# A change to a kernel

A Trainium2 kernel in Tile for eight cores. Each change is traced through the code before it is run; then its result is given, and at the end why.

## The inputs

From the reference program:

~~~python
D_MODEL = 1024
BATCH = 1
SEQ = 1024
DEPTH = 2
GROUP_WIDTH = D_MODEL // 2
D_MIX = 3 * GROUP_WIDTH
BLOCK = 128
RMS_EPS = 1e-6
NEG_INF = -1e30
MLA_HEADS = 8
MLA_NOPE_DIM = 64
MLA_ROPE_DIM = 32
MLA_QK_DIM = MLA_NOPE_DIM + MLA_ROPE_DIM
MLA_V_DIM = 64
MLA_Q_LORA = 256
MLA_KV_LORA = 128
ROPE_THETA = 10000.0
CONV_DIM = GROUP_WIDTH
CONV_WIDTH = 3
SWA_HEADS = 8
SWA_KV_HEADS = 2
SWA_GROUP = SWA_HEADS // SWA_KV_HEADS
SWA_HEAD_DIM = 64
SWA_WINDOW = 128
IN_SPLITS = (
    MLA_Q_LORA, MLA_KV_LORA, MLA_ROPE_DIM, GROUP_WIDTH,
    CONV_DIM, CONV_DIM, CONV_DIM, GROUP_WIDTH,
    SWA_HEADS * SWA_HEAD_DIM, SWA_KV_HEADS * SWA_HEAD_DIM,
    SWA_KV_HEADS * SWA_HEAD_DIM, GROUP_WIDTH,
)
IN_COLS = sum(IN_SPLITS)
kernel_name = "hymba_mla_shortconv_swa_hybrid"
_drawn_inputs = setup_float32
def setup_float32(seed: int = 0) -> dict:
    key = jax.random.key(0)
    ks = jax.random.split(key, 14)
    f32 = jnp.float32
    def nrm(k, shape, scale):
        return jax.random.normal(k, shape, f32) * scale
    def gain(k, n):
        return 1.0 + 0.02 * jax.random.normal(k, (DEPTH, n), f32)
    return {
        "x": jax.random.normal(ks[0], (BATCH, SEQ, D_MODEL), f32),
        "norm_g": gain(ks[1], D_MODEL),
        "w_in": nrm(ks[2], (DEPTH, D_MODEL, IN_COLS), D_MODEL ** -0.5),
        "mla_q_a_norm": gain(ks[3], MLA_Q_LORA),
        "mla_w_qb": nrm(ks[4], (DEPTH, MLA_Q_LORA, MLA_HEADS * MLA_QK_DIM), MLA_Q_LORA ** -0.5),
        "mla_kv_a_norm": gain(ks[5], MLA_KV_LORA),
        "mla_w_kvb": nrm(ks[6], (DEPTH, MLA_KV_LORA, MLA_HEADS * (MLA_NOPE_DIM + MLA_V_DIM)), MLA_KV_LORA ** -0.5),
        "mla_q_norm": gain(ks[7], MLA_QK_DIM),
        "mla_k_norm": gain(ks[8], MLA_QK_DIM),
        "conv_w": nrm(ks[9], (DEPTH, CONV_WIDTH, CONV_DIM), CONV_WIDTH ** -0.5),
        "swa_q_norm": gain(ks[10], SWA_HEAD_DIM),
        "swa_k_norm": gain(ks[11], SWA_HEAD_DIM),
        "swa_sinks": nrm(ks[12], (DEPTH, SWA_HEADS), 0.5),
        "w_out": nrm(ks[13], (DEPTH, D_MIX, D_MODEL), D_MIX ** -0.5),
    }
def setup_float32(seed=0):
    import zlib
    import numpy as np
    out = dict(_drawn_inputs(seed))
    spreads = {}
    factors = {'norm_g': 2.693,
     'mla_q_a_norm': 8.0,
     'mla_kv_a_norm': 8.0,
     'mla_q_norm': 8.0,
     'mla_k_norm': 8.0,
     'swa_q_norm': 8.0,
     'swa_k_norm': 8.0,
     'swa_sinks': 200.0}
    for name, (base, spread) in spreads.items():
        noise = np.random.default_rng([zlib.crc32(name.encode()), seed]).standard_normal(out[name].shape)
        drawn = base * np.exp(spread * noise) if base else spread * noise
        out[name] = __import__('jax').numpy.asarray(drawn.astype(out[name].dtype))
    for name, factor in factors.items():
        out[name] = (out[name] * factor).astype(out[name].dtype)
    return out
def setup_inputs():
    return {k: jnp.asarray(v).astype(jnp.bfloat16) for k, v in setup_float32(0).items()}
~~~

## The kernel

This version passes the check below. Parts that the changes do not touch are left out, as marked.

~~~python
import numpy as np
import ml_dtypes
import concourse.bass as bass
import concourse.tile as tile
from concourse import mybir
from concourse.libnrt import PhysicalAddress, get_dma_mask_from_physical, logical_to_physical_core_id
from concourse.kernels.custom_comms.operand import DstId, remote_transfer
A = mybir.AluOpType
F = mybir.ActivationFunctionType
BF = mybir.dt.bfloat16
H = mybir.dt.float16
F32 = mybir.dt.float32
X = mybir.AxisListType.X
POOL = mybir.EngineType.Pool
GROUPS = [list(range(8))]
# ... lines 16 to 20 left out
def _tables():
# ... lines 22 to 29 left out
    t["c128"] = np.concatenate([eye, blk, m, m.T], axis=1).astype(bf16)
# ... lines 31 to 34 left out
    bias = np.zeros((4, 128, 4, 256), np.float32)
    for first in range(2):
        for p in range(2):
            for s in range(4):
                h = (s % 2) * 2 + s // 2
                v = valid & ((kk >= 128) | (first == 0))
                bias[first * 2 + p, :, s] = np.where(v, -slopes[p * 4 + h] * dist, NEG)
    t["bias"] = bias.reshape(4 * 128, 1024).astype(bf16)
# ... lines 43 to 46 left out
    t["rope"] = np.concatenate([co, co, -si, si, flag], axis=1).astype(np.float32)
# ... lines 48 to 50 left out
def kernel(tc, ins, outs):
    nc = tc.nc
    T = _tables()
    D = {n: nc.inline_tensor(v, name="tab_" + n) for n, v in T.items()}
    out = outs[0][0]
    x_in = ins["x"][0]
    w_in, w_out = ins["w_in"], ins["w_out"]
    pid = nc.sync.partition_id()
    par = pid % 2
    vpid = nc.vector.partition_id()
    from contextlib import ExitStack
    with ExitStack() as es:
        cp = es.enter_context(tc.sbuf_pool(name="const", bufs=1))
        wp = es.enter_context(tc.sbuf_pool(name="w", bufs=1))
        ap_ = es.enter_context(tc.sbuf_pool(name="act", bufs=1))
        sp = es.enter_context(tc.sbuf_pool(name="small", bufs=2))
        pp = es.enter_context(tc.psum_pool(name="ps", bufs=1))
        nc.scalar.preload_act_table_set("natural_log_exp_and_others")
        def psF(shape, dt=F32):
            return pp.tile(shape, dt, name="psF", tag="F", bufs=8)
        x_bf = ap_.tile([128, 1024], BF, name="x_bf")
        nc.sync.dma_start(out=x_bf[:], in_=x_in)
        gx = cp.tile([128, 2, 1024], BF, name="gx")
        nc.scalar.dma_start(out=gx[:, 0, :], in_=ins["norm_g"][0:1, :].to_broadcast([128, 1024]))
        S_ = K()
        S_.ga = cp.tile([128, 6], BF, name="ga")
        nc.scalar.dma_start(out=S_.ga[:, 0:4], in_=ins["mla_q_a_norm"].rearrange("l (c p) -> p (l c)", p=128))
        nc.scalar.dma_start(out=S_.ga[:, 4:6], in_=ins["mla_kv_a_norm"].rearrange("l p -> p l"))
        c128 = cp.tile([128, 4, 128], BF, name="c128")
        nc.scalar.dma_start(out=c128[:].rearrange("p a b -> p (a b)"), in_=D["c128"][:, :])
# ... lines 81 to 85 left out
        onec = cp.tile([128, 1], BF, name="onec")
        nc.vector.memset(onec[:], 1.0)
        rope = cp.tile([128, 65], F32, name="rope")
        flag = rope[:, 64:65]
        bias = [cp.tile([128, 4, 256], BF, name=f"bias{b}") for b in range(2)]
        W = [K(), K()]
        prev_dma = []
        def wload(out, in_, eng=None):
            d = (eng or nc.sync).dma_start(out=out, in_=in_)
            if len(prev_dma) >= 4:
                tc.add_manual_dep(d.ins, prev_dma[-4].ins.name,
# ... lines 97 to 100 left out
        def load_weights(l, part):
            w = W[l]
            win = w_in[l].rearrange("(k p) n -> p k n", p=128)
            if part == 0:
                w.lat = wp.tile([128, 8, 416], BF, name=f"wlat{l}")
                w.qb = wp.tile([128, 2, 768], BF, name=f"wqb{l}")
                w.kvb = wp.tile([128, 1024], BF, name=f"wkvb{l}")
                for i in range(4):
                    wload(w.lat[:, 2 * i:2 * i + 2], win[:, 2 * i:2 * i + 2, 0:416])
                wload(w.kvb[:], ins["mla_w_kvb"][l])
                wload(w.qb[:], ins["mla_w_qb"][l].rearrange("(k p) n -> p k n", p=128))
            elif part == 1:
                w.sq = wp.tile([128, 8, 256], BF, name=f"wsq{l}", tag="wsq")
                w.skv = wp.tile([128, 8, 2, 64], BF, name=f"wskv{l}", tag="wskv")
                w.sg = wp.tile([128, 8, 256], BF, name=f"wsg{l}", tag="wsg")
                w.c = wp.tile([128, 8, 4, 256], BF, name=f"wc{l}", tag="wc")
                w.gm = wp.tile([128, 8, 512], BF, name=f"wgm{l}", tag="wgm", bufs=1)
                def half(dst, col):
                    for i in range(2):
                        wload(dst[:, 4 * i:4 * i + 4], win[:, 4 * i:4 * i + 4, bass.ds(col + par * 256, 256)])
                def ld_gm():
                    for i in range(4):
                        wload(w.gm[:, 2 * i:2 * i + 2], win[:, 2 * i:2 * i + 2, 416:928])
# ... lines 124 to 131 stand in the diff
                ld_gm()
                half(w.c[:, :, 3, :], 928 + 3 * 512)
                half(w.c[:, :, 1, :], 928 + 512)
            else:
                w.o = wp.tile([128, 8, 1024], BF, name=f"wo{l}", tag="wo", bufs=2)
                wo = w_out[l].rearrange("(c p) n -> p c n", p=128)
                wod = w_out[l].rearrange("(c q p) n -> p c q n", p=128, q=2)
                for i in range(2):
                    for q in range(2):
# ... lines 141 to 147 stand in the diff
            S_.gc = cp.tile([64, 2, 2], BF, name="gc")
# ... lines 149 to 167 stand in the diff
            nc.vector.tensor_copy(out=gaf[:, :, 2], in_=S_.ga[:, 4:6])
            for l in range(2):
                W[l].glf = gaf[:, l, :]
        def prep_small():
            sc = float(96 ** -0.5)
            g = nc.gpsimd
            cc, ss_ = rope[:, 0:32], rope[:, 32:64]
            gqf = cp.tile([128, 2, 32], F32, name="gqf")
            g.tensor_scalar(out=gqf[:], in0=S_.gq[:], scalar1=sc, scalar2=None, op0=A.mult)
            T4 = cp.tile([128, 2, 4, 32], F32, name="T4")
            for l in range(2):
                for i, src in ((0, gqf), (2, S_.gk)):
# ... lines 180 to 185 stand in the diff
            g.tensor_scalar(out=gcf[:], in0=S_.gc[:, :, 0], scalar1=sc, scalar2=None, op0=A.mult)
            g.tensor_tensor(out=gcol[0:64, :], in0=gcf[:], in1=S_.gc[:, :, 1], op=A.mult)
            gsw = cp.tile([128, 2], F32, name="gsw_")
            g.tensor_scalar(out=gsw[:], in0=S_.gs[:, :, 0], scalar1=0.125, scalar2=None, op0=A.mult)
            gsw2 = cp.tile([128, 2], F32, name="gsw2")
            g.tensor_tensor(out=gsw2[:], in0=gsw[:], in1=S_.gs[:, :, 1], op=A.mult)
            nsink = cp.tile([128, 2, 4], F32, name="nsink")
            for l in range(2):
                g.tensor_scalar(out=nsink[:, l, :].rearrange("p (h m) -> p h m", h=2),
                                in0=S_.sink[:, l, :].rearrange("p (m h) -> p h m", h=2), scalar1=-1.0, scalar2=None,
                                op0=A.mult)
            cwf = cp.tile([128, 2, 2, 3], F32, name="cwf")
# ... lines 198 to 204 stand in the diff
                w.cwf = cwf[:, l]
        def prep_diag(l):
            w = W[l]
            w.dg = cp.tile([128, 2, 3, 128], H, name=f"dg{l}")
            for m in range(2):
                for j in range(3):
                    nc.gpsimd.tensor_scalar(out=w.dg[:, m, j, :], in0=ident16[:], scalar1=w.cwf[:, m, j:j + 1],
                                            scalar2=None, op0=A.mult)
        def load_bias():
            bidx = (7 - pid) // 6
            nc.sync.dma_start(out=bias[1][:].rearrange("p a b -> p (a b)"), in_=D["bias"][bass.ds(par * 128, 128), :])
# ... lines 216 to 223 stand in the diff
        load_weights(1, 0)
        load_weights(1, 1)
        load_weights(1, 2)
        def rsqrt(out_, in_, scale, bias_ap):
            t = sp.tile(list(in_.shape), F32, name="rs_t", tag=f"rs{in_.shape[-1]}")
            nc.scalar.activation(out=t[:], in_=in_, func=F.Ln, bias=bias_ap, scale=scale)
            nc.scalar.activation(out=out_, in_=t[:], func=F.Exp, scale=-0.5)
        def arms():
            for arm in tc.SwitchCoreId([POOL], n=512):
                me = arm.logical % 8
                base = arm.logical - me
# ... lines 235 to 237 left out
                yield me, target, arm
# ... lines 239 to 242 left out
        def pair_send(name, dst, dst_slot, src_of):
            with tc.collective(replica_groups=GROUPS, shared_outs=[dst[:]], sems=1, stream="pair",
                               alternate_barrier_sems=True) as cc:
                for me, target, arm in arms():
                    tr = []
                    for d in range(2):
                        pa, mask = target((me & ~1) | d)
                        mask &= 0x00FF if d == (me & 1) else 0xFF00
                        assert mask.bit_count() == 8
                        tr.append(remote_transfer(dst_ids=[DstId(rid=pa.rid, pnc=pa.pnc)], dma_engine_mask=mask,
                                                  remote_sem=cc.sems[0].sem, src=src_of(d), dst=dst_slot(me & 1)))
                    cc.remote_dma_fused(tr)
                cc.wait_inc(cc.sems[0], 16, acquire=[dst[:]], expected_ns=2500)
        def one_send(dst, src, to, stream, wide=False):
            with tc.collective(replica_groups=GROUPS, shared_outs=[dst[:]], sems=1, stream=stream,
                               alternate_barrier_sems=True) as cc:
                for me, target, arm in arms():
                    pa, mask = target(to(me))
                    assert not wide or mask.bit_count() == 16
                    cc.remote_dma_fused([remote_transfer(
                        dst_ids=[DstId(rid=pa.rid, pnc=pa.pnc)], dma_engine_mask=mask if wide else low8(mask),
                        remote_sem=cc.sems[0].sem, src=src[:], dst=dst[:])])
                cc.wait_inc(cc.sems[0], 16 if wide else 8, acquire=[dst[:]], expected_ns=2500)
        def chip(dst, src, **pat):
            with tc.collective(replica_groups=GROUPS, shared_outs=[dst[:]], sems=1, stream="chip",
# ... lines 268 to 284 stand in the diff
        nc.vector.memset(kTm[96:97, :], 1.0)
        tpar = nc.tensor.partition_id() % 2
# ... lines 287 to 293 stand in the diff
            t = ap_.tile(shape, F32, name="gt", tag="gt", bufs=1)
            nc.scalar.activation(out=t[:], in_=xc[:], func=F.Exp, scale=-1.0)
            nc.scalar.activation(out=t[:], in_=t[:], func=F.Ln, bias=1.0)
            s = ap_.tile(shape, H, name="gs16", tag="gs16", bufs=1)
            nc.scalar.activation(out=s[:], in_=t[:], func=F.Exp, scale=-1.0)
            return s
        def gate_c(xc, s, shape, name):
            g = ap_.tile(shape, H, name=name, tag=name)
            nc.vector.tensor_tensor(out=g[:], in0=xc[:], in1=s[:], op=A.mult)
            return g
        warm = cp.tile([128, 512], H, name="warm")
        nc.vector.memset(warm[:], 0.0)
        def heat(n):
            pw = psF([128, 512])
# ... lines 308 to 327 stand in the diff
            nc.vector.tensor_scalar(out=hr[0][:], in0=xgf[:, 0:512], scalar1=r[:], scalar2=None, op0=A.mult)
            nc.scalar.activation(out=hr[1][:], in_=xgf[:, 512:1024], func=F.Copy, scale=r[:])
            hown = ap_.tile([128, 8, 128], H, name="hown", tag="hown")
            for n in range(2):
                pt = psF([128, 4, 128], H)
# ... lines 333 to 343 left out
            else:
                xg = wp.tile([128, 8, 2, 512], BF, name="xg", tag="wo", bufs=2)
            pl = psF([128, 3, 128])
            pm = psF([128, 64])
# ... lines 348 to 356 left out
            lsq = ap_.tile([128, 3, 128], BF, name="lsq", tag="lsq")
            nc.scalar.activation(out=lsq[:], in_=pl[:], func=F.Square)
            lat = ap_.tile([128, 3, 128], H, name="lat", tag="lat")
            for m in (2, 0, 1):
                nc.vector.tensor_scalar(out=lat[:, m, :], in0=pl[:, m, :], scalar1=w.glf[:, m:m + 1], scalar2=None,
                                        op0=A.mult)
# ... lines 363 to 368 stand in the diff
            pkvs = [psF([128, 4, 128]) for n in range(2)]
            for n in range(2):
                nc.tensor.matmul(pkvs[n][:], lhsT=lat[:, 2, :], rhs=w.kvb[:, n * 512:(n + 1) * 512],
                                 start=True, stop=True)
            pqs = []
            for n in range(2):
                pq = psF([128, 4, 96])
                for m in range(2):
# ... lines 377 to 382 stand in the diff
            nc.vector.tensor_scalar(out=eq[:], in0=mkr[:, 32:33], scalar1=EPS / 256, scalar2=EPS * EPS, op0=A.mult,
                                    op1=A.add)
            rkv = sp.tile([128, 1], F32, name="rkv")
            rsqrt(rkv[:], mkr[:, 33:34], 1.0 / 128, epst[:])
            kr2 = sp.tile([128, 32], F32, name="kr2")
            skr = sp.tile([128, 1], F32, name="skr")
            nc.scalar.activation(out=kr2[:], in_=mkr[:, 0:32], func=F.Square, accum_out=skr[:])
            sqk = ap_.tile([128, 8, 64], F32, name="sqk", tag="sqk")
            for n in range(2):
                nc.scalar.activation(out=sqk[:, 4 * n:4 * n + 4], in_=pkvs[n][:, :, 0:64], func=F.Square, scale=rkv[:])
            sqq = ap_.tile([128, 8, 96], F32, name="sqq", tag="sqq")
            for n in range(2):
                nc.scalar.activation(out=sqq[:, 4 * n:4 * n + 4], in_=pqs[n][:], func=F.Square)
            for n in range(2):
                nc.scalar.activation(out=qkv_s[:, 4 * n:4 * n + 4, 192:256], in_=pkvs[n][:, :, 64:128], func=F.Copy,
                                     scale=rkv[:])
            kt = sp.tile([128, 32], F32, name="kt")
            ku = sp.tile([128, 32], F32, name="ku")
            nc.vector.tensor_tensor(out=kt[:], in0=mkr[:, 0:32], in1=w.k1, op=A.mult)
            nc.vector.tensor_tensor(out=ku[:, 0:16], in0=mkr[:, 16:32], in1=w.k2[:, 0:16], op=A.mult)
            nc.vector.tensor_tensor(out=ku[:, 16:32], in0=mkr[:, 0:16], in1=w.k2[:, 16:32], op=A.mult)
            nc.vector.tensor_tensor(out=kt[:], in0=kt[:], in1=ku[:], op=A.add)
            ek = sp.tile([128, 1], F32, name="ek")
            nc.vector.tensor_scalar(out=ek[:], in0=skr[:], scalar1=1.0 / 96, scalar2=EPS, op0=A.mult, op1=A.add)
            q1 = ap_.tile([128, 8, 32], F32, name="q1", tag="q1")
            q2 = ap_.tile([128, 8, 32], F32, name="q2", tag="q2")
            st = sp.tile([128, 16], F32, name="st")
            def qrope(n):
                hs = slice(4 * n, 4 * n + 4)
                nc.vector.tensor_tensor(out=q1[:, hs], in0=pqs[n][:, :, 64:96],
                                        in1=w.t1.unsqueeze(1).to_broadcast([128, 4, 32]), op=A.mult)
                nc.vector.tensor_tensor(out=q2[:, hs, 0:16], in0=pqs[n][:, :, 80:96],
                                        in1=w.t2[:, 0:16].unsqueeze(1).to_broadcast([128, 4, 16]), op=A.mult)
                nc.vector.tensor_tensor(out=q2[:, hs, 16:32], in0=pqs[n][:, :, 64:80],
                                        in1=w.t2[:, 16:32].unsqueeze(1).to_broadcast([128, 4, 16]), op=A.mult)
            qrope(0)
            nc.vector.tensor_reduce(out=st[:, 8:16], in_=sqk[:], axis=X, op=A.add)
            rk = sp.tile([128, 8], F32, name="rk")
            rsqrt(rk[:], st[:, 8:16], 1.0 / 96, ek[:])
            qrope(1)
            nc.vector.tensor_reduce(out=st[:, 0:8], in_=sqq[:], axis=X, op=A.add)
            rq = sp.tile([128, 8], F32, name="rq")
            rsqrt(rq[:], st[:, 0:8], 1.0 / 96, eq[:])
            rkk = sp.tile([128, 8], F32, name="rkk")
            nc.vector.tensor_scalar(out=rkk[:], in0=rk[:], scalar1=rkv[:], scalar2=None, op0=A.mult)
            for n in range(2):
                hs = slice(4 * n, 4 * n + 4)
                nc.vector.tensor_tensor(out=qkv_s[:, hs, 96:160], in0=pkvs[n][:, :, 0:64],
                                        in1=rkk[:, hs].unsqueeze(2).to_broadcast([128, 4, 64]), op=A.mult)
            nc.vector.tensor_tensor(out=qkv_s[:, :, 160:192], in0=kt[:].unsqueeze(1).to_broadcast([128, 8, 32]),
                                    in1=rk[:].unsqueeze(2).to_broadcast([128, 8, 32]), op=A.mult)
            nc.vector.tensor_tensor(out=q1[:], in0=q1[:], in1=q2[:], op=A.add)
            for n in range(2):
                hs = slice(4 * n, 4 * n + 4)
                nc.vector.tensor_tensor(out=qkv_s[:, hs, 0:64], in0=pqs[n][:, :, 0:64],
                                        in1=rq[:, hs].unsqueeze(2).to_broadcast([128, 4, 64]), op=A.mult)
            nc.vector.tensor_tensor(out=qkv_s[:, :, 64:96], in0=q1[:],
                                    in1=rq[:].unsqueeze(2).to_broadcast([128, 8, 32]), op=A.mult)
            qkv = ap_.tile([128, 8, 258], H, name="qkv", tag="qkv")
            chip(qkv, qkv_s, rearrange="R p S f -> S p R f")
            def proj_mm(pc, wt, ms=(0, 1)):
                for m in ms:
                    for k in range(8):
                        nc.tensor.matmul(pc[:, m], lhsT=wt[:, k, m * 128:(m + 1) * 128], rhs=h2[:, :, k, :],
                                         start=(k == 0), stop=(k == 7))
            def ptile():
                return psF([128, 2, 2, 128])
            def fl(pc):
                return pc[:].rearrange("p m b c -> p m (b c)")
            yoc = ap_.tile([128, 2, 2, 128], BF, name="yoc", tag="yoc")
            yos = ap_.tile([128, 2, 2, 128], H, name="yos", tag="yos")
            SW = {}
            def swa1(b):
                nms = sp.tile([128, 4], F32, name="nms")
                pss = [psF([128, 2, 256]) for i in range(2)]
                for i in range(2):
                    nc.tensor.matmul(pss[i][:], lhsT=ident, rhs=bias[b][:, 2 * i:2 * i + 2, :], start=True, stop=False)
# ... lines 460 to 464 left out
                for i in range(2):
                    ps = pss[i]
                    nc.vector.tensor_reduce(out=nms[:, 2 * i:2 * i + 2], in_=ps[:], axis=X, op=A.max, negate=True)
                nc.vector.tensor_tensor(out=nms[:], in0=nms[:], in1=w.nsink, op=A.min)
                tmp = sp.tile([128, 4], F32, name="tmps")
                nc.vector.tensor_tensor(out=tmp[:], in0=nms[:], in1=w.nsink, op=A.subtract)
                SW[b] = (pss, nms, tmp)
            def swaexp(b):
                pss, nms, tmp = SW[b]
                ls = sp.tile([128, 4], F32, name="ls")
                p = ap_.tile([128, 4, 256], H, name="pswa", tag="pswa")
                for hh in range(4):
                    nc.scalar.activation(out=p[:, hh, :], in_=pss[hh // 2][:, hh % 2, :], func=F.Exp,
                                         bias=nms[:, hh:hh + 1], accum_out=ls[:, hh:hh + 1])
                es_ = sp.tile([128, 4], F32, name="es_")
                nc.scalar.activation(out=es_[:], in_=tmp[:], func=F.Exp)
                SW[b] = (p, ls, es_)
            def swa1b(b):
                p, ls, es_ = SW[b]
                nc.vector.tensor_tensor(out=ls[:], in0=ls[:], in1=es_[:], op=A.add)
                rls = sp.tile([128, 4], F32, name="rls")
                nc.vector.reciprocal(out=rls[:], in_=ls[:])
                dl = ap_.tile([128, 4, 128], H, name="dl", tag="dl")
                for s in range(4):
                    nc.vector.tensor_scalar(out=dl[:, s, :], in0=ident16[:], scalar1=rls[:, s:s + 1], scalar2=None,
                                            op0=A.mult)
                SW[b] = (p, dl)
            def swa2(b):
                p, dl = SW[b]
                pTs_ = ap_.tile([128, 8, 128], H, name="pTs_", tag="pTs_")
                for g in range(2):
                    pt = psF([128, 4, 128])
# ... lines 497 to 504 left out
            def swa3(b):
                pTs_ = SW[b]
                po = psF([128, 2, 128])
                for hi in range(2):
                    for m in range(2):
                        for kb in range(2):
                            nc.tensor.matmul(po[64 * hi:64 * hi + 64, m, :], lhsT=vS[:, b + kb, :],
                                             rhs=pTs_[:, 2 * (2 * hi + m) + kb, :], start=(kb == 0), stop=(kb == 1))
                SW[b] = po
            def swa4(b):
# ... lines 515 to 520 stand in the diff
                                 rhs=h2[:, :, k, :], start=(k == 0), stop=(k == 7))
            ssk = ap_.tile([64, 256], BF, name="ssk", tag="ssk")
            nc.scalar.activation(out=ssk[:], in_=pk[0:64, 0:256], func=F.Square)
            pv = psF([128, 2, 64])
            for b in range(2):
# ... lines 526 to 529 left out
            ha = ap_.tile([128, 196], H, name="ha", tag="ha")
            vS = ap_.tile([128, 3, 64], H, name="vS", tag="vS")
            nc.scalar.copy(out=vS[:, 1:3, :], in_=pv[:])
            nc.scalar.copy(out=ha[:, 128:192], in_=pv[:, 1, :])
# ... lines 534 to 536 left out
            for hf in range(2):
                nc.vector.tensor_tensor(out=kT[64 * hf:64 * hf + 64, 128:384], in0=pk[0:64, 0:256], in1=rsk[:],
                                        op=A.mult)
            nc.vector.tensor_copy(out=ha[:, 0:128], in_=kT[:, 256:384])
            psq = ptile()
            proj_mm(psq, w.sq)
            ssq = ap_.tile([128, 2, 256], BF, name="ssq", tag="ssq")
            nc.scalar.activation(out=ssq[:], in_=fl(psq), func=F.Square)
            U = ap_.tile([128, 2, 260], H, name="U", tag="U")
            pc2 = ptile()
            proj_mm(pc2, w.c[:, :, 2, :])
            pmq = psF([128, 2, 256])
            nc.tensor.matmul(pmq[:], lhsT=blk, rhs=ssq[:], start=True, stop=True)
            rsq_ = ap_.tile([128, 2, 256], F32, name="rsq_", tag="rsq_")
            rsqrt(rsq_[:].rearrange("p a b -> p (a b)"), pmq[:].rearrange("p a b -> p (a b)"), 1.0, epst[:])
            qT2 = ap_.tile([128, 2, 2, 128], H, name="qT2", tag="qT2")
            nc.vector.scalar_tensor_tensor(out=qT2[:].rearrange("p a b c -> p a (b c)"), in0=fl(psq), scalar=w.gsw,
# ... lines 554 to 568 stand in the diff
            def tr(dst, c0, b0):
                for b in range(b0, b0 + 4):
                    nc.tensor.transpose(dst[0:96, b * 128:(b + 1) * 128], qkv[:, b, c0:c0 + 96], ident16[:])
            def ev(dst, src, hf, g):
                cs = slice(hf * 512, (hf + 1) * 512)
                if g == "q":
                    nc.vector.tensor_scalar(out=dst[0:96, cs], in0=src[0:96, cs], scalar1=w.gcol, scalar2=None,
                                            op0=A.mult)
                elif hf:
                    nc.vector.tensor_copy(out=dst[0:96, cs], in_=src[0:96, cs])
                else:
                    nc.scalar.copy(out=dst[0:96, cs], in_=src[0:96, cs])
            tr(ptk, 96, 0)
            tr(ptk, 96, 4)
            tr(ptq, 0, 4)
            tr(ptq, 0, 0)
            ev(kTm, ptk, 0, "k")
# ... lines 586 to 591 stand in the diff
                two = t >= 2
                nm = sp.tile([128, 2], H, name="nm", bufs=4)
                nm2 = sp.tile([128, 2, 2], F32, name="nm2") if two else None
                nms_[t] = nm
                for i in range(2):
                    qb = 2 * t + i
                    d0 = qb * 128
                    for kh in range(1 + two):
                        a = kh * 512
                        n = min(d0 + 128, a + 512) - a
                        ps = psF([128, 512])
                        if d0 > a:
                            e = min(d0 - a, 512)
                            nc.tensor.matmul(ps[:, 0:e], lhsT=qT[0:96, d0:d0 + 128], rhs=kTm[0:96, a:a + e],
                                             start=True, stop=True)
                        if d0 - a < 512:
                            nc.tensor.matmul(ps[:, d0 - a:n], lhsT=ident, rhs=maskq, start=True, stop=False)
                            nc.tensor.matmul(ps[:, d0 - a:n], lhsT=qT[0:96, d0:d0 + 128], rhs=kTm[0:96, d0:d0 + 128],
                                             start=False, stop=True)
                        dst = nm2[:, kh, i:i + 1] if two else nm[:, i:i + 1]
                        nc.vector.tensor_reduce(out=dst, in_=ps[:, 0:n], axis=X, op=A.max, negate=True)
                if two:
                    nc.vector.tensor_tensor(out=nm[:], in0=nm2[:, 0, :], in1=nm2[:, 1, :], op=A.min)
            def aug(t):
                pn = psF([128, 512])
# ... lines 617 to 621 left out
            def sexp(t):
                for jp in range(t + 1):
                    ps = psF([128, 512])
                    last = jp == t
                    for u in range(2):
                        j = 2 * jp + u
                        kk_ = kTm[0:97, j * 128:(j + 1) * 128]
                        if not last:
                            nc.tensor.matmul(ps[:, u * 256:u * 256 + 256], lhsT=kk_, rhs=qT[0:97, t * 256:t * 256 + 256],
                                             start=True, stop=True)
                        else:
                            q0 = j * 128
                            nc.tensor.matmul(ps[:, u * 256:u * 256 + 128], lhsT=ident, rhs=maskt, start=True,
                                             stop=False)
                            nc.tensor.matmul(ps[:, u * 256:u * 256 + 128], lhsT=kk_, rhs=qT[0:97, q0:q0 + 128],
                                             start=False, stop=True)
                            if u == 0:
                                nc.tensor.matmul(ps[:, 128:256], lhsT=kk_, rhs=qT[0:97, q0 + 128:q0 + 256],
                                                 start=True, stop=True)
                    n = 384 if last else 512
                    pT = ap_.tile([128, 512], H, name="pT", tag="pT", bufs=8)
                    nc.scalar.activation(out=pT[:, 0:n], in_=ps[:, 0:n], func=F.Exp)
                    pTs[t, jp] = pT
            def pv_mm(t):
                po = psF([128, 2, 66])
# ... lines 647 to 652 left out
                rl = sp.tile([128, 2, 1], F32, name="rl")
                nc.vector.reciprocal(out=rl[:], in_=po[:, :, 64:65])
                nc.vector.tensor_tensor(out=o_s[:, 2 * t:2 * t + 2, :], in0=po[:, :, 0:64],
                                        in1=rl[:].to_broadcast([128, 2, 64]), op=A.mult)
            psg = ptile()
            pc3 = ptile()
# ... lines 659 to 662 left out
            proj_mm(pc3, w.c[:, :, 3, :], (0,))
# ... lines 664 to 666 left out
            proj_mm(pc3, w.c[:, :, 3, :], (1,))
# ... lines 668 to 670 left out
            cgx = gate_a(fl(pc3), [128, 2, 256])
            smax(0)
            aug(1)
            proj_mm(psg, w.sg, (0,))
            pv_mm(3)
            sexp(1)
            swa2(1)
            aug(0)
            proj_mm(psg, w.sg, (1,))
# ... lines 680 to 685 stand in the diff
                                    scalar1=flag, scalar2=None, op0=A.mult)
            swa1(0)
            pv_mm(1)
            swa3(1)
            sgx = gate_a(fl(psg), [128, 2, 256])
# ... lines 691 to 694 left out
            pc1 = ptile()
            proj_mm(pc1, w.c[:, :, 1, :])
            sgc = gate_c(cgx, cgs, [128, 2, 256], "sgc")
            swa1b(0)
            sgs = gate_b(sgx, [128, 2, 256])
            gb = ap_.tile([128, 2, 256], H, name="gb", tag="gb")
            nc.vector.tensor_tensor(out=gb[:], in0=fl(pc1), in1=sgc[:], op=A.mult)
            py = psF([128, 2, 256])
            for m in range(2):
# ... lines 704 to 734 stand in the diff
            for n in range(2):
                sl = slice(n * 512, (n + 1) * 512)
                nc.scalar.copy(out=oth[:, sl], in_=pps[n][:])
            one_send(prt, oth, lambda me: me ^ 1, "pair", wide=True)
            pt = psF([128, 4, 128], H)
            for i in range(4):
                nc.tensor.transpose(pt[:, i, :], ym[:, i * 128:(i + 1) * 128], ident16[:])
            ymT = ap_.tile([128, 4, 128], H, name="ymT", tag="ymT")
            nc.vector.tensor_copy(out=ymT[:], in_=pt[:])
# ... lines 744 to 777 stand in the diff
~~~

## The check

Each version is built for the chip and then run in the instruction-level simulator with its race detector on. The run must end, and the outputs must be finite and agree with the reference within bounds. A version can fail by a data race, a semaphore race, a deadlock, NaN or inf, wrong values, a read of memory that it has not written, or a refusal by the build. The simulator fills memory that was never written with NaN and refuses most reads of bytes that still belong to an earlier tile. Tile gives a tile its slot at its first write; tiles of one tag take their slots in the order in which the code first writes them, while other ready work may be reordered; a deadlock over slots is found when the kernel is built. The race detector takes semaphore waits and drains, with what follows from them, as order. Queue order serves between TensorE's matmuls and transposes, except in the row-tile case below; on another engine it does not order a compute instruction's write after an earlier compute instruction's read, whatever the distance. It also counts as data races, when nothing orders them, two engines on one PSUM bank and 32-partition quadrant, reads included; two matmuls from different row tiles of one tiling mode into one bank and quadrant; and two Pool instructions in which different Q7 cores both read or both write the same 16 partitions, the cores being counted from each operand's start partition. A wait on an engine's compute instruction covers its earlier compute instructions. Most reads of SBUF or PSUM bytes last written under another tensor's name are refused, padding included.

## Change 1, to the kernel above

~~~diff
--- before.py
+++ after.py
@@ -124,8 +124,14 @@
                 wload(w.skv[:, :, 0, :], win[:, :, bass.ds(3488 + par * 64, 64)])
                 wload(w.skv[:, :, 1, :], win[:, :, bass.ds(3616 + par * 64, 64)])
                 half(w.sq, 2976)
+                if l == 0:
+                    next(smalls)
                 half(w.c[:, :, 2, :], 928 + 2 * 512)
+                if l == 0:
+                    next(smalls)
                 half(w.c[:, :, 0, :], 928)
+                if l == 0:
+                    next(smalls)
                 if l == 0:
                     load_bias()
                 half(w.sg, 3744)
@@ -141,7 +147,7 @@
                         wload(w.o[:, 2 * i + q], wod[:, bass.ds(2 + 2 * i + par, 1), q, :].rearrange("p c n -> p (c n)"))
                 for i in range(4):
                     wload(w.o[:, 4 + i], wo[:, i])
-        def load_small():
+        def small_dmas():
             e = nc.sync
             S_.gq = cp.tile([128, 2, 32], BF, name="gq")
             S_.gk = cp.tile([128, 2, 32], BF, name="gk")
@@ -149,19 +155,25 @@
             S_.cw = cp.tile([128, 2, 2, 3], BF, name="cw")
             S_.gs = cp.tile([128, 2, 2], BF, name="gs")
             S_.sink = cp.tile([128, 2, 4], BF, name="sink")
+            e.dma_start(out=rope[:], in_=D["rope"][bass.ds(pid * 128, 128), :])
             e.dma_start(out=S_.gq[:], in_=ins["mla_q_norm"][:, 64:96].unsqueeze(0).to_broadcast([128, 2, 32]))
             e.dma_start(out=S_.gk[:], in_=ins["mla_k_norm"][:, 64:96].unsqueeze(0).to_broadcast([128, 2, 32]))
-            e.dma_start(out=S_.gc[:, :, 0], in_=ins["mla_q_norm"][:, 0:64].rearrange("l p -> p l"))
-            e.dma_start(out=S_.gc[:, :, 1], in_=ins["mla_k_norm"][:, 0:64].rearrange("l p -> p l"))
+            yield
             for h in range(2):
                 e.dma_start(out=S_.gs[64 * h:64 * h + 64, :, 0], in_=ins["swa_q_norm"].rearrange("l p -> p l"))
                 e.dma_start(out=S_.gs[64 * h:64 * h + 64, :, 1], in_=ins["swa_k_norm"].rearrange("l p -> p l"))
+            yield
+            e.dma_start(out=S_.gc[:, :, 0], in_=ins["mla_q_norm"][:, 0:64].rearrange("l p -> p l"))
+            e.dma_start(out=S_.gc[:, :, 1], in_=ins["mla_k_norm"][:, 0:64].rearrange("l p -> p l"))
             e.dma_start(out=S_.sink[:], in_=ins["swa_sinks"][:, bass.ds(par * 4, 4)].unsqueeze(0)
                         .to_broadcast([128, 2, 4]))
+            yield
             for l in range(2):
                 for m in range(2):
                     e.dma_start(out=S_.cw[:, l, m, :],
                                 in_=ins["conv_w"][l][:, bass.ds(m * 128 + par * 256, 128)].rearrange("j p -> p j"))
+            yield
+        smalls = small_dmas()
         def prep_lat():
             gaf = cp.tile([128, 2, 3], F32, name="gaf")
             nc.vector.tensor_copy(out=gaf[:, :, 0:2], in_=S_.ga[:, 0:4].rearrange("p (l c) -> p l c", l=2))
@@ -180,6 +192,11 @@
                     g.tensor_tensor(out=T4[:, l, i, :], in0=src[:, l, :], in1=cc, op=A.mult)
                     g.tensor_tensor(out=T4[:, l, i + 1, 0:16], in0=src[:, l, 16:32], in1=ss_[:, 0:16], op=A.mult)
                     g.tensor_tensor(out=T4[:, l, i + 1, 16:32], in0=src[:, l, 0:16], in1=ss_[:, 16:32], op=A.mult)
+            for l in range(2):
+                W[l].t1, W[l].t2, W[l].k1, W[l].k2 = (T4[:, l, i, :] for i in range(4))
+        def prep_small2():
+            sc = float(96 ** -0.5)
+            g = nc.gpsimd
             gcol = cp.tile([96, 2], F32, name="gcol")
             g.memset(gcol[64:96, :], 1.0)
             gcf = cp.tile([64, 2], F32, name="gcf")
@@ -198,7 +215,6 @@
             g.tensor_copy(out=cwf[:], in_=S_.cw[:])
             for l in range(2):
                 w = W[l]
-                w.t1, w.t2, w.k1, w.k2 = (T4[:, l, i, :] for i in range(4))
                 w.gcol = gcol[:, l:l + 1]
                 w.gsw = gsw2[:, l:l + 1]
                 w.nsink = nsink[:, l, :]
@@ -216,8 +232,7 @@
             nc.sync.dma_start(out=bias[0][:].rearrange("p a b -> p (a b)"),
                               in_=D["bias"][bass.ds((bidx * 2 + par) * 128, 128), :])
         load_weights(0, 0)
-        nc.sync.dma_start(out=rope[:], in_=D["rope"][bass.ds(pid * 128, 128), :])
-        load_small()
+        next(smalls)
         load_weights(0, 1)
         load_weights(0, 2)
         nc.sync.dma_start(out=gx[:, 1, :], in_=ins["norm_g"][1:2, :].to_broadcast([128, 1024]))
@@ -268,17 +283,6 @@
                                alternate_barrier_sems=True) as cc:
                 n = cc.remote_dma_broadcast_einops(dst[:], src[:], remote_sem=cc.sems[0], **pat)
                 cc.wait_inc(cc.sems[0], n, acquire=[dst[:]])
-        def gate(ps, shape, name):
-            xc = ap_.tile(shape, H, name="gxc", tag="gxc", bufs=2)
-            nc.vector.tensor_scalar(out=xc[:], in0=ps, scalar1=-40.0, scalar2=None, op0=A.max)
-            t = ap_.tile(shape, F32, name="gt", tag="gt", bufs=1)
-            nc.scalar.activation(out=t[:], in_=xc[:], func=F.Exp, scale=-1.0)
-            nc.scalar.activation(out=t[:], in_=t[:], func=F.Ln, bias=1.0)
-            s = ap_.tile(shape, H, name="gs16", tag="gs16", bufs=1)
-            nc.scalar.activation(out=s[:], in_=t[:], func=F.Exp, scale=-1.0)
-            g = ap_.tile(shape, H, name=name, tag=name)
-            nc.vector.tensor_tensor(out=g[:], in0=xc[:], in1=s[:], op=A.mult)
-            return g
         qkv_s = ap_.tile([128, 8, 258], H, name="qkv_s")
         nc.vector.memset(qkv_s[:, :, 256:258], 1.0)
         kTm = ap_.tile([128, 1024], H, name="kTm")
@@ -287,7 +291,7 @@
         E_ = mybir.EngineType
         es.enter_context(tc.manual_schedule(engines={E_.PE, E_.Activation, E_.DVE, E_.Pool}))
         def gate_a(ps, shape):
-            xc = ap_.tile(shape, H, name="gxc", tag="gxc", bufs=2)
+            xc = ap_.tile(shape, H, name="gxc", tag="gxc", bufs=3)
             nc.vector.tensor_scalar(out=xc[:], in0=ps, scalar1=-40.0, scalar2=None, op0=A.max)
             return xc
         def gate_b(xc, shape):
@@ -308,20 +312,20 @@
             for _ in range(n):
                 nc.tensor.matmul(pw[:], lhsT=warm[:, 0:128], rhs=warm[:], start=True, stop=True)
         heat(8)
-        x_cur = [x_bf[:, 0:512], x_bf[:, 512:1024]]
+        x_cur = x_bf
         for l in range(2):
             w = W[l]
-            ss = sp.tile([128, 2], F32, name="ss")
+            ss = sp.tile([128, 3], F32, name="ss")
             if l == 0:
                 xgf = ap_.tile([128, 1024], F32, name="xgf", tag="xgf")
+            for i, (a, b) in enumerate(((0, 512), (512, 768), (768, 1024))):
+                junk = ap_.tile([128, 512], BF, name="junk", tag="junk")
+                nc.scalar.activation(out=junk[:, 0:b - a], in_=x_cur[:, a:b], func=F.Square, accum_out=ss[:, i:i + 1])
             for n in range(2):
                 sl = slice(n * 512, (n + 1) * 512)
-                junk = ap_.tile([128, 512], BF, name="junk", tag="junk")
-                nc.scalar.activation(out=junk[:], in_=x_cur[n], func=F.Square, accum_out=ss[:, n:n + 1])
-                if l == 0 or n == 1:
-                    nc.vector.tensor_tensor(out=xgf[:, sl], in0=x_cur[n], in1=gx[:, l, sl], op=A.mult)
+                nc.vector.tensor_tensor(out=xgf[:, sl], in0=x_cur[:, sl], in1=gx[:, l, sl], op=A.mult)
             sst = sp.tile([128, 1], F32, name="sst")
-            nc.vector.tensor_tensor(out=sst[:], in0=ss[:, 0:1], in1=ss[:, 1:2], op=A.add)
+            nc.vector.tensor_reduce(out=sst[:], in_=ss[:], axis=X, op=A.add)
             r = sp.tile([128, 1], F32, name="r")
             rsqrt(r[:], sst[:], 1.0 / 1024, epst[:])
             hr = [ap_.tile([128, 512], H, name=f"hr{n}", tag=f"hr{n}") for n in range(2)]
@@ -363,6 +367,11 @@
             def gm_mm(a, b):
                 for k in range(a, b):
                     nc.tensor.matmul(pg[:], lhsT=hown[:, k, :], rhs=w.gm[:, k, :], start=(k == 0), stop=(k == 7))
+            if l == 1:
+                pg = psF([128, 512])
+                gm_mm(0, 3)
+            else:
+                heat(2)
             nc.tensor.matmul(pm[:, 33:34], lhsT=lsq[:, 2, :], rhs=onec[:], start=True, stop=True)
             nc.tensor.matmul(pm[:, 32:33], lhsT=lsq[:, 0, :], rhs=onec[:], start=True, stop=False)
             nc.tensor.matmul(pm[:, 32:33], lhsT=lsq[:, 1, :], rhs=onec[:], start=False, stop=True)
@@ -377,6 +386,10 @@
                     nc.tensor.matmul(pq[:], lhsT=lat[:, m, :], rhs=w.qb[:, m, n * 384:(n + 1) * 384],
                                      start=(m == 0), stop=(m == 1))
                 pqs.append(pq)
+            if l == 1:
+                gm_mm(3, 8)
+            else:
+                heat(5)
             mkr = sp.tile([128, 34], F32, name="mkr")
             nc.vector.tensor_copy(out=mkr[:], in_=pm[:, 0:34])
             eq = sp.tile([128, 1], F32, name="eq")
@@ -515,6 +528,8 @@
                 po = SW[b]
                 nc.vector.tensor_tensor(out=yos[:, b], in0=po[:], in1=gsw[:, :, b * 128:(b + 1) * 128],
                                         op=A.mult)
+            if l == 0:
+                prep_small2()
             pk = psF([128, 512])
             for k in range(8):
                 nc.tensor.matmul(pk[0:64, 0:256].rearrange("p (a b) -> p a b", a=2), lhsT=w.skv[:, k, 0, :],
@@ -554,15 +569,6 @@
                                            in1=rsq_[:], op0=A.mult, op1=A.mult)
             csb = ap_.tile([128, 2, 256], H, name="csb", tag="csb")
             nc.scalar.copy(out=csb[:], in_=fl(pc2))
-            pc0 = ptile()
-            proj_mm(pc0, w.c[:, :, 0, :])
-            nc.vector.tensor_tensor(out=U[:, :, 2:258], in0=fl(pc0), in1=csb[:], op=A.mult)
-            nc.vector.tensor_copy(out=ha[:, 192:196].rearrange("p (a b) -> p a b", a=2), in_=U[:, :, 256:258])
-            hl = ap_.tile([128, 196], H, name="hl", tag="hl")
-            one_send(hl, ha, lambda me: (me + 2) % 8, "pair")
-            prep_diag(l)
-            if l == 1:
-                nc.gpsimd.memset(xg[:], 0.0)
             qT = ap_.tile([128, 1024], H, name="qT", tag="qT")
             ptq = psF([128, 1024], H)
             ptk = psF([128, 1024], H)
@@ -586,6 +592,16 @@
             ev(kTm, ptk, 1, "k")
             ev(qT, ptq, 1, "q")
             ev(qT, ptq, 0, "q")
+            pc0 = ptile()
+            proj_mm(pc0, w.c[:, :, 0, :])
+            nc.vector.tensor_tensor(out=U[:, :, 2:258], in0=fl(pc0), in1=csb[:], op=A.mult)
+            nc.vector.tensor_copy(out=ha[:, 192:196].rearrange("p (a b) -> p a b", a=2), in_=U[:, :, 256:258])
+            hl = ap_.tile([128, 196], H, name="hl", tag="hl")
+            one_send(hl, ha, lambda me: (me + 2) % 8, "pair")
+            prep_diag(l)
+            if l == 1:
+                nc.gpsimd.memset(xg[:], 0.0)
+                gmx = gate_a(pg[:], [128, 512])
             o_s = ap_.tile([128, 8, 64], H, name="o_s", tag="o_s")
             nms_ = {}
             def smax(t):
@@ -680,6 +696,9 @@
             pv_mm(2)
             sexp(0)
             cgs = gate_b(cgx, [128, 2, 256])
+            if l == 1:
+                gms = gate_b(gmx, [128, 512])
+                gm = gate_c(gmx, gms, [128, 512], "gm")
             nc.vector.tensor_copy(out=kT[:, 0:128], in_=hl[:, 0:128])
             nc.vector.tensor_copy(out=vS[:, 0, :], in_=hl[:, 128:192])
             nc.vector.tensor_scalar(out=U[:, :, 0:2], in0=hl[:, 192:196].rearrange("p (a b) -> p a b", a=2),
@@ -704,31 +723,31 @@
                 for j in range(3):
                     nc.tensor.matmul(py[:, m, :], lhsT=w.dg[:, m, j, :], rhs=U[:, m, j:j + 256], start=(j == 0),
                                      stop=(j == 2))
-            pg = psF([128, 512])
-            gm_mm(0, 4)
+            if l == 0:
+                pg = psF([128, 512])
+                gm_mm(0, 8)
+                gmx = gate_a(pg[:], [128, 512])
             swa2(0)
-            gm_mm(4, 8)
             for m in range(2):
                 nc.vector.tensor_tensor(out=yoc[:, :, m, :], in0=py[:, m, :].rearrange("p (b c) -> p b c", b=2),
                                         in1=gb[:, m, :].rearrange("p (b c) -> p b c", b=2), op=A.mult)
             gsw = gate_c(sgx, sgs, [128, 2, 256], "gswa")
             swa4(1)
-            gmx = gate_a(pg[:], [128, 512])
+            if l == 0:
+                gms = gate_b(gmx, [128, 512])
+                gm = gate_c(gmx, gms, [128, 512], "gm")
             swa3(0)
             swa4(0)
-            gms = gate_b(gmx, [128, 512])
-            gm = gate_c(gmx, gms, [128, 512], "gm")
             ym = ap_.tile([128, 512], H, name="ym", tag="ym")
             nc.vector.tensor_tensor(out=ym[:], in0=o_r[:].rearrange("p a b -> p (a b)"), in1=gm[:], op=A.mult)
             prt = ap_.tile([128, 1024], H, name="prt", tag="prt")
             oth = ap_.tile([128, 1024], H, name="oth", tag="oth")
             pps = [psF([128, 512]) for n in range(2)]
-            pos = [psF([128, 512]) for n in range(2)]
             def g_mm(ps, who, n, cs):
                 sl = slice(n * 512, (n + 1) * 512)
                 for c in cs:
                     nc.tensor.matmul(ps[n][:], lhsT=(yoc, yos)[c // 2][:, bass.ds(who, 1), c % 2, :].rearrange("p a b -> p (a b)"),
-                                     rhs=w.o[:, c, sl], start=(c == 0), stop=(c == 3 and ps is pps))
+                                     rhs=w.o[:, c, sl], start=(c == 0), stop=(c == 3))
             for cs in ((0, 1), (2, 3)):
                 for n in range(2):
                     g_mm(pps, 1 - tpar, n, cs)
@@ -744,34 +763,34 @@
             xr = ap_.tile([128, 1024], F32, name="xr", tag="xr")
             for n in range(2):
                 sl = slice(n * 512, (n + 1) * 512)
-                nc.vector.tensor_tensor(out=xr[:, sl], in0=x_cur[n], in1=prt[:, sl], op=A.add)
+                nc.vector.tensor_tensor(out=xr[:, sl], in0=x_cur[:, sl], in1=prt[:, sl], op=A.add)
             x_new = ap_.tile([128, 1024], F32 if l == 0 else BF, name=f"x_new{l}", tag="x_new")
-            for n in range(2):
-                sl = slice(n * 512, (n + 1) * 512)
-                g_mm(pos, tpar, n, (0, 1, 2, 3))
-                for c in range(4):
-                    nc.tensor.matmul(pos[n][:], lhsT=ymT[:, c, :], rhs=w.o[:, 4 + c, sl], start=False, stop=(c == 3))
-                nc.vector.tensor_tensor(out=x_new[:, sl], in0=pos[n][:], in1=xr[:, sl], op=A.add)
-                if l == 0 and n == 0:
-                    xgf = ap_.tile([128, 1024], F32, name="xgf", tag="xgf")
-                    nc.vector.tensor_tensor(out=xgf[:, sl], in0=x_new[:, sl], in1=gx[:, 1, sl], op=A.mult)
+            if l == 0:
+                xgf = ap_.tile([128, 1024], F32, name="xgf", tag="xgf")
+            for (a, b) in ((0, 512), (512, 768), (768, 1024)):
+                po_ = psF([128, 512])
+                for c in range(8):
+                    lhs = ((yoc, yos)[c // 2][:, bass.ds(tpar, 1), c % 2, :].rearrange("p a b -> p (a b)") if c < 4
+                           else ymT[:, c - 4, :])
+                    nc.tensor.matmul(po_[:, 0:b - a], lhsT=lhs, rhs=w.o[:, c, a:b], start=(c == 0), stop=(c == 7))
+                nc.vector.tensor_tensor(out=x_new[:, a:b], in0=po_[:, 0:b - a], in1=xr[:, a:b], op=A.add)
             if l == 1:
-                with tc.collective(replica_groups=GROUPS, shared_outs=[xg[:]], sems=2, stream="fin",
-                                   alternate_barrier_sems=True) as cc:
-                    for n in range(2):
+                for n in range(2):
+                    with tc.collective(replica_groups=GROUPS, shared_outs=[xg[:, :, n, :]], sems=1, stream=f"fin{n}",
+                                       alternate_barrier_sems=True) as cc:
                         sl = slice(n * 512, (n + 1) * 512)
                         for me, target, arm in arms():
                             pa, mask = target(0)
                             cc.remote_dma_fused([remote_transfer(
                                 dst_ids=[DstId(rid=pa.rid, pnc=pa.pnc)], dma_engine_mask=mask,
-                                remote_sem=cc.sems[n].sem, src=x_new[:, sl], dst=xg[:, me, n, :])])
+                                remote_sem=cc.sems[0].sem, src=x_new[:, sl], dst=xg[:, me, n, :])])
                             if me == 0:
                                 tot = 0
                                 for r2 in range(8):
                                     ps_ = logical_to_physical_core_id(arm.logical + r2, arm.node_id_4, trn_type="TRN2")
                                     tot += get_dma_mask_from_physical(ps_, arm.pa.phys).bit_count()
-                                cc.wait_inc(cc.sems[n], tot, acquire=[xg[:, :, n, :]])
+                                cc.wait_inc(cc.sems[0], tot, acquire=[xg[:, :, n, :]])
                 for n in range(2):
                     sl = slice(n * 512, (n + 1) * 512)
                     nc.sync.dma_start(out=out[:, sl].rearrange("(r p) d -> p r d", p=128), in_=xg[:, :, n, :])
-            x_cur = [x_new[:, 0:512], x_new[:, 512:1024]]
+            x_cur = x_new
~~~

### Trace

1. The hunks in order.
 - `load_weights`: three `next(smalls)` calls for `l == 0`.
 - `load_small` becomes the generator `small_dmas`, now including the `rope` load.
 - `prep_small` is split; `gcol`, `gsw2`, `nsink` and `cwf` move to `prep_small2`.
 - The old `gate` helper is removed.
 - `gxc` goes from 2 to 3 buffers.
 - `x_cur` becomes one tile; `ss` has 3 columns with a `tensor_reduce`.
 - In layer 1, `pg` (PSUM tag F) is filled early; layer 0 gets `heat`.
 - `prep_small2` runs before `pk`.
 - The `pc0`/`one_send`/`prep_diag` block moves below the transposes, with an early `gmx`.
 - In layer 1, `gms` and `gm` move up behind `cgs`; layer 0 keeps them late.
 - The output products become three column blocks `po_`.
 - The final gather becomes two collectives, `fin0` and `fin1`.

2. Generator trips. The body has four `yield`s. The first `next(smalls)` after `load_weights(0, 0)` issues `rope`, `gq`, `gk`. Inside `load_weights(0, 1)` the second issues `gs`, the third `gc` and `sink`, the fourth `cw`. That makes four calls and four yields, so there is no StopIteration, and `l == 1` calls none. `smalls = small_dmas()` stands before `load_weights(0, 0)`.

3. Does each preparation follow its loads? `prep_small` keeps `gq`, `gk`, `rope`, all in the first trip; its call is in left-out lines. `prep_small2` reads `gc`, `gs`, `sink`, `cw`, all traced before the layer loop. Its results `w.gsw`, `w.gcol`, `w.nsink`, `w.cwf` are first used at `qT2`, `ev`, `swa1` and `prep_diag`, all below the call. `sc` and `g` are redefined in it. Nothing missing here.

4. `ss`: columns 0, 1, 2 are written by `accum_out=ss[:, i:i + 1]` for widths 512, 256, 256, and the reduction reads exactly those three. `junk[:, 0:b - a]` is never read. In layer 1 `x_cur` is the F32 tile `x_new`, all 1024 columns written by the three blocks. `xgf` for layer 1 is created under `if l == 0:` at the layer's end and first written at the next layer's top. Both halves are covered.

5. PSUM in layer 1: could `pg` exhaust the eight F buffers? `pl`, `pm`, `pg`, two `pkvs`, two `pqs` make seven. By `pk` the readers of `pl` and `pm` are already written. `pg` is drained by `gate_a(pg[:], [128, 512])` after `pc0`, before any `smax`. No overflow shows in the printed lines. The interrupted chain `gm_mm(0, 3)` … `gm_mm(3, 8)` has its own bank, so no other `start` clears its bits (PSUM page of the Trainium skill: `first_mm` clears only the bank its output lies in).

6. `gxc` in layer 1: `gmx`, `cgx`, `sgx` may be live together, which is three tiles in three buffers. In layer 0 the order is `cgx`, `sgx`, `gmx`, also three. That tag is served.

7. What of the other tags in the gate? `gate_b` is unchanged: `t` with `tag="gt", bufs=1`, and `s = ap_.tile(shape, H, name="gs16", tag="gs16", bufs=1)`. One buffer for every gate's result. How do the `gs16` tiles now succeed each other?
 Layer 0: `cgs` is written, `sgc = gate_c(cgx, cgs, ...)` reads it; `sgs` is written, `gsw = gate_c(sgx, sgs, ...)` reads it; then `gms`, then `gm`. Each reader precedes the next writer, so one buffer suffices.
 Layer 1, from the added lines:
 `cgs = gate_b(cgx, [128, 2, 256])`
 `gms = gate_b(gmx, [128, 512])`
 `gm = gate_c(gmx, gms, [128, 512], "gm")`
 and only after `swa1(0)`, `pv_mm(1)`, `swa3(1)`, `sgx`, `pc1`:
 `sgc = gate_c(cgx, cgs, [128, 2, 256], "sgc")`.

8. Running this by hand. ScalarE: Exp and Ln into `gt` for `cgx`, then Exp into the sole `gs16` slot, now `cgs`. Next Exp and Ln into a new `gt`; the previous `gt` has been read by the last Exp, so that slot frees. Then Exp into `gs16` for `gms`: its slot is needed at this first write, and it belongs to `cgs` until `sgc` has read it. `sgc` is a `nc.vector.tensor_tensor`.
 VectorE: the first instruction after these gates that concerns them is the `gm` product, which reads `gms`. It precedes the `kT[:, 0:128]` copy, the `vS` copy, the `U` edge, `swa1(0)`'s reductions, `sgx`, and `sgc`.
 So `gms` waits for `sgc`; `sgc` stands behind `gm` on VectorE; `gm` waits for `gms`. That is a cycle.

9. Can reordering break it? `tc.manual_schedule(engines={E_.PE, E_.Activation, E_.DVE, E_.Pool})` is entered before the layers and names both engines of the cycle, so their instructions keep the written order. No DVE instruction other than `sgc` releases `cgs`. Is `cgs` perhaps a different tag by its shape? The tag is the literal "gs16" for both shapes, 1024 bytes per partition each. The three buffers of `gxc` do not help, since that tag holds the gate inputs.

10. Remaining places. `gate` has no use in the printed lines. `x_new` of layer 1 reuses the `x_new` slot; the readers of the old one, both `xr` sums, precede its first write. `po_` starts at `c == 0` and stops at `c == 7`, columns within one bank. `pos` has no printed use left. In the gather, core 0's wait for `fin0` needs only the other cores' sends, and they wait for no data that core 0 sends in the gather; the builder's treatment of a sliced `shared_outs` is not shown, and nothing printed makes it fail.

11. Weighing. The single-buffer `gs16` cycle in layer 1 is certain under the written order and is a slot cycle, so it is met while the kernel is built, before any value or race could be examined. The forecast is a deadlock: `gms` waits for a slot that only the later `sgc` frees, while `gm` blocks VectorE in between.

Verdict before the run: it deadlocks (chance of passing: 4 in 100).

### Result

The version deadlocked.

~~~text
concourse.bass_interp.DeadlockException: Deadlock detected!
Tile gs16_4184 (needed by I-4185, InstActivation from kernel.py::302) is waiting for a slot of tag 'gs16' (without tag= or offset=, a tile's tag is its name) of pool 'act' (bufs=1); all of that tag's slots are held by gs16_4179.
If the tiles on a line above must be live at the same time, raise bufs= for their tag or give some of them another tag.
Core 0, ins I-4187, InstTensorTensor from kernel.py::306 deadlocked waiting for instruction I-4185, InstActivation from kernel.py::302 to complete in instruction I-4187
Core 0, ins I-4188, InstTensorCopy from kernel.py::702 deadlocked waiting for instruction I-4187, InstTensorTensor from kernel.py::306 to start in instruction I-4188
Core 0, ins I-4189, InstTensorCopy from kernel.py::703 deadlocked waiting for instruction I-4188, InstTensorCopy from kernel.py::702 to start in instruction I-4189
Core 0, ins I-4190, InstTensorScalarPtr from kernel.py::704 deadlocked waiting for instruction I-4189, InstTensorCopy from kernel.py::703 to start in instruction I-4190
Core 0, ins I-4196, InstMatmult from kernel.py::476 deadlocked waiting for instruction I-4188, InstTensorCopy from kernel.py::702 to complete in instruction I-4196
Core 0, ins I-4197, InstMatmult from kernel.py::476 deadlocked waiting for instruction I-4188, InstTensorCopy from kernel.py::702 to complete in instruction I-4197
Core 0, ins I-4197, InstMatmult from kernel.py::476 deadlocked waiting for instruction I-4196, InstMatmult from kernel.py::476 to start in instruction I-4197
Core 0, ins I-4198, InstMatmult from kernel.py::476 deadlocked waiting for instruction I-4196, InstMatmult from kernel.py::476 to start in instruction I-4198
Core 0, ins I-4198, InstMatmult from kernel.py::476 deadlocked waiting for
~~~

## Trying a fix

Steps 7 to 9 found it: `gs16_4179` is `cgs`, `gs16_4184` is `gms`, needed by I-4185 at line 302, the last Exp of `gate_b`. I-4187 at line 306 is the `gm` product, I-4188 the `kT[:, 0:128]` copy behind it. The message is cut. Multiplying `sgc` before `gms` frees the only slot.

~~~diff
--- before.py
+++ after.py
@@ -698,4 +698,5 @@
             cgs = gate_b(cgx, [128, 2, 256])
             if l == 1:
+                sgc = gate_c(cgx, cgs, [128, 2, 256], "sgc")
                 gms = gate_b(gmx, [128, 512])
                 gm = gate_c(gmx, gms, [128, 512], "gm")
@@ -714,5 +715,6 @@
             pc1 = ptile()
             proj_mm(pc1, w.c[:, :, 1, :])
-            sgc = gate_c(cgx, cgs, [128, 2, 256], "sgc")
+            if l == 0:
+                sgc = gate_c(cgx, cgs, [128, 2, 256], "sgc")
             swa1b(0)
             sgs = gate_b(sgx, [128, 2, 256])
~~~

In layer 1 the order becomes `cgs`, `sgc`, `gms`, `gm`, `sgs`, `gsw`: each reader precedes the next `gs16` write. Layer 0 keeps its order, and no tile gains bytes. `sgc` waits only for work written before it, and VectorE already had to wait there for `gms`. The remaining risk is a fault hidden behind the deadlock, such as in the two `fin` collectives on slices of `xg` or in left-out lines. Chance of passing: 83 in 100.

The patched version passed the check.

The pass confirms that the order `cgs`, `sgc`, `gms`, `gm` removes the deadlock and that no further fault hid behind it for the check; the patched version was not run on a chip. The patch cures the fault. It keeps the early gate of layer 1 and gives up only the later place of `sgc` there: its product now stands ahead of the `kT` and `vS` copies and of `swa1(0)` on VectorE.

## Why change 1 failed

The deciding rule is that a tag with one buffer gives its slot to the next tile only when the last reader of the present one is done, so that reader must not stand behind work that needs the next tile. It comes from `bufs=1` on `gs16` and from the message. Before the change, `gms` came after both `sgc` and `gsw`, which protected the single slot.

On a chip. The build stops while the instructions are being ordered, so no program exists and nothing reaches a chip.

The trace in hindsight. The forecast was right, by the true cause. Steps 7 and 8 decided it, and step 9 closed the escape through reordering.

Three steps are false in details that do not bear on the verdict. Step 7 lists `cgs = gate_b(cgx, [128, 2, 256])` among the added lines, but the diff shows it as an unchanged line; the order it gives is right. Step 6 counts three live `gxc` tiles, but in written order at most two are live: in layer 1 `gm` has read `gmx` before `sgx` is written, and in layer 0 `sgc` has read `cgx` before `gmx` is written. Its conclusion that the tag is served stands. Step 10 says that core 0's wait for `fin0` needs only the other cores' sends, but `for r2 in range(8)` counts core 0's own send too. It also names only the `xr` sums as readers of the old `x_new`, where the Squares and the `xgf` products of layer 1 read it as well, earlier. Recounted and right: four `yield`s against four `next(smalls)` calls; `ss` widths 512, 256, 256; seven F tiles up to the second `pq`.

Step 3 rests on a left-out line for the call of `prep_small`, and step 10 leaves open how the builder treats a sliced `shared_outs`. Step 5 counts only printed tiles. The failing run stopped in the build and does not settle all of these; the patched version's pass does, as far as the check sees, since it differs only in where layer 1 writes `sgc`.

To carry over. When a change moves a helper's call ahead of the reader of its previous result under a manual schedule, count the live results of each tag inside the helper, not only the tag whose `bufs` the change raised, and check whether the freeing reader must come after work that needs the next tile, on its own engine or through waits between engines.
